# A change to a kernel

A Trainium2 kernel in Tile for eight cores. Each change is traced through the code before it is run; then its result is given, and at the end why.

## The inputs

From the reference program:

~~~python
D_MODEL = 1024
BATCH = 1
SEQ = 512
DEPTH = 1
CHUNK = 64
EPS = 1e-6
LRU_WIDTH = D_MODEL
LRU_HEADS = 8
LRU_HEAD_DIM = LRU_WIDTH // LRU_HEADS
LRU_CONV = 4
LRU_C = 8.0
CONV_WIDTH = D_MODEL
CONV_GROUPS = 8
CONV_K = 3
N_BRANCHES = 2
IN_COLS = 2 * LRU_WIDTH + 3 * CONV_WIDTH + N_BRANCHES * D_MODEL
PEER_HEADS = 8
PEER_NKEYS = 128
PEER_N = PEER_NKEYS * PEER_NKEYS
PEER_DKEY = 256
PEER_HALF = PEER_DKEY // 2
PEER_TOPK = 16
PEER_BLOCK = 128
kernel_name = "hybrid_rglru_shortconv_peer"
_drawn_inputs = setup_float32
def setup_float32(seed: int = 0) -> dict:
    key = jax.random.key(0)
    ks = jax.random.split(key, 20)
    f = jnp.float32
    L = DEPTH
    def nrm(k, shape, scale):
        return jax.random.normal(k, shape, f) * scale
    x = nrm(ks[0], (BATCH, SEQ, D_MODEL), 1.0)
    norm1_g = 1.0 + nrm(ks[1], (L, D_MODEL), 0.02)
    w_in = nrm(ks[2], (L, D_MODEL, IN_COLS), D_MODEL ** -0.5)
    conv_a_w = nrm(ks[3], (L, LRU_CONV, LRU_WIDTH), LRU_CONV ** -0.5)
    conv_a_b = nrm(ks[4], (L, LRU_WIDTH), 0.01)
    w_a = nrm(ks[5], (L, LRU_HEADS, LRU_HEAD_DIM, LRU_HEAD_DIM), LRU_HEAD_DIM ** -0.5)
    b_a = nrm(ks[6], (L, LRU_WIDTH), 0.01)
    w_x = nrm(ks[7], (L, LRU_HEADS, LRU_HEAD_DIM, LRU_HEAD_DIM), LRU_HEAD_DIM ** -0.5)
    b_x = nrm(ks[8], (L, LRU_WIDTH), 0.01)
    a_init = jax.random.uniform(ks[9], (L, LRU_WIDTH), f, 0.9, 0.999)
    sig = a_init ** (1.0 / LRU_C)
    lru_lambda = jnp.log(sig) - jnp.log1p(-sig)
    conv_b_w = nrm(ks[10], (L, CONV_K, CONV_WIDTH), CONV_K ** -0.5)
    w_out = nrm(ks[11], (L, D_MODEL, D_MODEL), D_MODEL ** -0.5)
    norm2_g = 1.0 + nrm(ks[12], (L, D_MODEL), 0.02)
    peer_wq = nrm(ks[13], (L, D_MODEL, PEER_HEADS * PEER_DKEY), D_MODEL ** -0.5)
    peer_subkeys = nrm(ks[14], (L, PEER_HEADS, 2, PEER_NKEYS, PEER_HALF), PEER_HALF ** -0.5)
    peer_u = nrm(ks[15], (L, PEER_N, D_MODEL), D_MODEL ** -0.5)
    peer_v = nrm(ks[16], (L, PEER_N, D_MODEL), PEER_HEADS ** -0.5)
    final_g = 1.0 + nrm(ks[17], (D_MODEL,), 0.02)
    return {"x": x, "norm1_g": norm1_g, "w_in": w_in, "conv_a_w": conv_a_w, "conv_a_b": conv_a_b,
            "w_a": w_a, "b_a": b_a, "w_x": w_x, "b_x": b_x, "lru_lambda": lru_lambda,
            "conv_b_w": conv_b_w, "w_out": w_out, "norm2_g": norm2_g, "peer_wq": peer_wq,
            "peer_subkeys": peer_subkeys, "peer_u": peer_u, "peer_v": peer_v, "final_g": final_g}
def setup_float32(seed=0):
    import zlib
    import numpy as np
    out = dict(_drawn_inputs(seed))
    spreads = {}
    factors = {'b_a': 51.297, 'b_x': 38.198, 'final_g': 8.238}
    for name, (base, spread) in spreads.items():
        noise = np.random.default_rng([zlib.crc32(name.encode()), seed]).standard_normal(out[name].shape)
        drawn = base * np.exp(spread * noise) if base else spread * noise
        out[name] = __import__('jax').numpy.asarray(drawn.astype(out[name].dtype))
    for name, factor in factors.items():
        out[name] = (out[name] * factor).astype(out[name].dtype)
    return out
def setup_inputs():
    return {k: jnp.asarray(v).astype(jnp.bfloat16) for k, v in setup_float32(0).items()}
~~~

## The kernel

This version passes the check below.

~~~python
from concourse import mybir
import concourse.bass as bass
from concourse.masks import make_identity
BF = mybir.dt.bfloat16
F32 = mybir.dt.float32
U32 = mybir.dt.uint32
A = mybir.AluOpType
AF = mybir.ActivationFunctionType
AX = mybir.AxisListType
GROUPS = [list(range(8))]
EPS = 1e-6
def input_shard_spec():
    a = ("core_a", "core_b", "hbm")
    return {
        "conv_a_w": (None, None, a),
        "conv_a_b": (None, a),
        "w_a": (None, a, None, None),
        "b_a": (None, a),
        "w_x": (None, a, None, None),
        "b_x": (None, a),
        "lru_lambda": (None, a),
        "conv_b_w": (None, None, a),
        "peer_wq": (None, None, a),
        "peer_subkeys": (None, a, None, None, None),
        "peer_u": (None, a, None),
        "peer_v": (None, a, None),
    }
def kernel(tc, ins, outs):
    nc = tc.nc
    pid = nc.sync.partition_id()
    out = outs[0][0]
    E = mybir.EngineType
    with tc.sbuf_pool(name="sb", bufs=1) as sb, tc.psum_pool(name="ps", bufs=1) as ps:
        mgr = [sb.tile([128, 8, 32], BF, name=f"mgr{h}") for h in range(2)]
        xall = [sb.tile([128, 8, 8, 32], BF, name=f"xall{h}") for h in range(2)]
        pk = [sb.tile([128, 96], BF, name=f"pk{h}") for h in range(2)]
        gt = [sb.tile([128, 8, 256], BF, name=f"gt{m}") for m in range(4)]
        orx = [sb.tile([64, 8, 256], BF, name=f"orx{m}") for m in range(3)]
        orl = [sb.tile([128, n], BF, name=f"orl{d}") for d, n in enumerate((512, 384, 128))]
        fin = [sb.tile([128, 1024], BF, name=f"fin{m}") for m in range(3)]
        fil = [sb.tile([128, 512], BF, name=f"fil{d}") for d in range(2)]
        shared = [t[:] for t in mgr + xall + pk + gt + orx + orl + fin + fil]
        with tc.collective(replica_groups=GROUPS, shared_outs=shared, sems=21) as cc:
            sems = list(cc.sems)
            def send(dst, src, **how):
                sem = sems.pop(0)
                inc = cc.remote_dma_broadcast_einops(dst, src, remote_sem=sem, **how)
                cc.wait_inc(sem, inc, acquire=[dst])
            K = dict(tc=tc, nc=nc, ins=ins, out=out, sb=sb, ps=ps, pid=pid, send=send, mgr=mgr,
                     xall=xall, pk=pk, gt=gt, orx=orx, orl=orl, fin=fin, fil=fil)
            with tc.manual_schedule(engines={E.PE, E.DVE, E.Activation, E.SP, E.Pool}):
                with tc.sbuf_pool(name="arena", bufs=1) as arena:
                    body(arena=arena, **K)
def rstd(nc, r, ms, nhalf, eps=EPS):
    nc.gpsimd.tensor_scalar(out=r, in0=ms, scalar1=eps, scalar2=None, op0=A.add)
    nc.gpsimd.tensor_tensor(out=r, in0=r, in1=nhalf[0 : r.shape[0], 0:1], op=A.pow)
class At:
    def __init__(self, arena, offset):
        self.arena, self.offset = arena, offset
    def tile(self, shape, dtype, name, bufs=1):
        n = {BF: 2, F32: 4, U32: 4}[dtype]
        for s in shape[1:]:
            n *= s
        n = (n + 31) // 32 * 32
        if not hasattr(self, "seen"):
            self.seen = {}
        if name not in self.seen:
            self.seen[name] = self.offset
            self.offset += n * bufs
        return self.arena.tile(shape, dtype, name=name, bufs=bufs, offset=self.seen[name])
def body(*, tc, nc, ins, out, sb, arena, ps, pid, send, mgr, xall, pk, gt, orx, orl, fin, fil):
    V, S, T, P = nc.vector, nc.scalar, nc.tensor, nc.gpsimd
    ld = nc.sync.dma_start
    a_x, a_w, a_v, ea = At(arena, 0), At(arena, 16384), At(arena, 30720), At(arena, 63488)
    def mm_tile(name="mm", bufs=4):
        return ps.tile([128, 512], F32, name=name, bufs=bufs)
    def tp_tile():
        return ps.tile([128, 8, 128], BF, name="tp", bufs=2)
    lam = ea.tile([1, 128], BF, name="lam")
    nc.scalar.dma_start(out=lam[:], in_=ins["lru_lambda"][:, :])
    a_g = At(arena, 47104)
    g1 = a_g.tile([128, 1024], BF, name="g1")
    nc.scalar.dma_start(out=g1[:], in_=ins["norm1_g"][0:1, :].broadcast_to([128, 1024]))
    rows = ea.tile([10, 128], BF, name="rows")
    nhalf = sb.tile([128, 1], F32, name="nhalf")
    P.memset(nhalf[:], -0.5)
    P.dma_start(out=rows[0:4], in_=ins["conv_a_w"][0])
    P.dma_start(out=rows[7:10], in_=ins["conv_b_w"][0])
    x = a_x.tile([128, 4, 1024], BF, name="x")
    xsrc = ins["x"][0].rearrange("(m p) d -> m p d", p=128)
    win = a_w.tile([128, 8, 7, 128], BF, name="win")
    wsrc = ins["w_in"][0].rearrange("(k p) (s c) -> s p k c", p=128, s=7)
    def ld_x(m):
        ld(out=x[:, m], in_=xsrc[m])
    def ld_w(s):
        ld(out=win[:, :, s], in_=wsrc[s][:, :, bass.ds(pid * 128, 128)])
    ld_x(0)
    ld_x(1)
    ld_w(0)
    ld_w(1)
    ld(out=rows[4:5], in_=ins["conv_a_b"][:, :])
    ld(out=rows[5:6], in_=ins["b_a"][:, :])
    ld(out=rows[6:7], in_=ins["b_x"][:, :])
    ld_x(2)
    wa = ea.tile([128, 2, 128], BF, name="wa")
    ld(out=wa[:, 0], in_=ins["w_a"][0, 0])
    ld(out=wa[:, 1], in_=ins["w_x"][0, 0])
    ld_x(3)
    for s in (4, 2, 3, 5, 6):
        ld_w(s)
    xo = ea.tile([128, 2, 256], BF, name="xo")
    for h in range(2):
        for b in range(4):
            for m in range(2):
                r = b * 32 + m * 16
                ld(out=xo[r : r + 16, h],
                   in_=ins["x"][0][bass.ds(pid * 16 + (2 * h + m) * 128, 16), b * 256 : b * 256 + 256])
    g2T = sb.tile([128, 8], BF, name="g2T")
    ld(out=g2T[:], in_=ins["norm2_g"][0].rearrange("(q k) -> q k", k=8))
    wout = a_v.tile([128, 8, 1024], BF, name="wout")
    wo_src = ins["w_out"][0].rearrange("(k p) d -> p k d", p=128)
    for q in range(4):
        ld(out=wout[:, 2 * q : 2 * q + 2], in_=wo_src[:, 2 * q : 2 * q + 2])
    usrc = ins["peer_u"][0].rearrange("(n i) (b c) -> b i n c", i=32, b=4)
    ur = {}
    def ld_u(e):
        ur[e] = a_v.tile([128, 8, 256], BF, name="ur", bufs=4)
        for b in range(4):
            ld(out=ur[e][b * 32 : b * 32 + 32], in_=usrc[b][:, 8 * e : 8 * e + 8])
    wq = sb.tile([128, 8, 256], BF, name="wq")
    sk = ea.tile([128, 2, 128], BF, name="sk")
    seen = sb.tile([1, 8], BF, name="seen")
    def hold(ap):
        ld(out=seen[:], in_=ap)
    ident = sb.tile([128, 128], BF, name="ident")
    make_identity(nc, ident[:])
    onesb = sb.tile([128, 128], BF, name="onesb")
    V.memset(onesb[:], 1.0)
    onesf = sb.tile([32, 128], F32, name="onesf")
    V.memset(onesf[:], 1.0)
    xap = ea.tile([128, 515], BF, name="xap")
    V.memset(xap[:, 0:3], 0.0)
    cvp = ea.tile([128, 514], BF, name="cvp")
    V.memset(cvp[:, 0:2], 0.0)
    wt = mm_tile("va", 2)
    def warm_up(n):
        for _ in range(n):
            T.matmul(wt[:, 0:128], lhsT=onesb[:], rhs=onesb[:], start=True, stop=True)
    warm_up(18)
    lt = mm_tile()
    T.matmul(lt[:, 0:1], lhsT=lam[:], rhs=onesb[0:1, 0:1], start=True, stop=True)
    sp = ea.tile([128, 1], F32, name="sp")
    S.activation(sp[:], lt[:, 0:1], AF.Softplus, scale=-1.0)
    c4 = ea.tile([128, 1], F32, name="c4")
    V.tensor_scalar(out=c4[:], in0=sp[:], scalar1=-4.0, scalar2=None, op0=A.mult)
    warm_up(28)
    warm = ea.tile([128, 1], F32, name="warm")
    ss = ea.tile([128, 4], F32, name="ss")
    mse = ea.tile([128, 4], F32, name="mse")
    xT = a_x.tile([128, 8, 512], BF, name="xT")
    junk = a_g.tile([128, 1024], BF, name="junk")
    xn, r1 = {}, {}
    def squares(m):
        S.activation(junk[:], x[:, m], AF.Square, scale=1.0 / 32, accum_out=ss[:, m : m + 1])
        r1[m] = mse[:, m : m + 1]
        rstd(nc, r1[m], ss[:, m : m + 1], nhalf)
    def gain(m):
        xn[m] = ea.tile([128, 1024], BF, name="xn", bufs=2)
        V.tensor_tensor(out=xn[m][:], in0=x[:, m], in1=g1[:], op=A.mult)
    def scale(m):
        for d in (0, 512):
            V.tensor_scalar(out=xn[m][:, d : d + 512], in0=xn[m][:, d : d + 512],
                            scalar1=r1[m], scalar2=None, op0=A.mult)
    flipped = {}
    def flip(m, eng):
        tp = flipped[m] = tp_tile()
        for k in range(8):
            T.transpose(tp[:, k], xn[m][:, k * 128 : k * 128 + 128], ident[:])
        if eng is not None:
            flip_out(m, eng)
    def flip_half(m, d, eng):
        dst = xT[:, d : d + 4, m * 128 : m * 128 + 128]
        (V.tensor_copy if eng is V else S.copy)(dst, flipped[m][:, d : d + 4])
    def flip_out(m, eng):
        flip_half(m, 0, eng)
        flip_half(m, 4, eng)
    def proj(s, h, acc):
        for k in range(8):
            T.matmul(acc, lhsT=win[:, k, s], rhs=xT[:, k, h * 256 : h * 256 + 256], start=k == 0,
                     stop=k == 7)
    def f32t(name):
        return ea.tile([128, 256], F32, name=name, bufs=1)
    def bft(name):
        return ea.tile([128, 256], BF, name=name, bufs=1)
    vec = sb.tile([128, 10], F32, name="vec")
    hb = ea.tile([128, 2], F32, name="hb")
    dg = ea.tile([128, 7, 128], BF, name="dg")
    def diag(*cols):
        for q, col in cols:
            V.tensor_scalar(out=dg[:, q], in0=ident[:], scalar1=vec[:, col : col + 1],
                            scalar2=None, op0=A.mult)
    def vectors():
        vt = tp_tile()
        T.transpose(vt[:, 0, 0:10], rows[:], ident[0:10, 0:10])
        V.tensor_copy(vec[:], vt[:, 0, 0:10])
        diag((0, 0), (1, 1), (2, 2), (3, 3))
        P.tensor_scalar(out=hb[:], in0=vec[:, 5:7], scalar1=0.5, scalar2=None, op0=A.mult)
    hh = ea.tile([128, 512], F32, name="hh")
    W = [dict() for _ in range(2)]
    def lru_conv(h):
        w, c = W[h], h * 256
        acc = mm_tile()
        for q in range(4):
            T.matmul(acc[:, 0:256], lhsT=dg[:, q], rhs=xap[:, c + q : c + q + 256], start=q == 0,
                     stop=q == 3)
        w["xc"] = bft(f"xc{h}")
        S.activation(w["xc"][:], acc[:, 0:256], AF.Identity, bias=vec[:, 4:5])
    def lru_gates(h):
        lru_gates_mm(h)
        lru_gates_dve(h)
    def lru_gates_mm(h):
        w = W[h]
        acc = mm_tile()
        for q in range(2):
            T.matmul(acc[:, q * 256 : q * 256 + 256], lhsT=wa[:, q], rhs=w["xc"][:], start=True,
                     stop=True)
        w["tr"], w["ti"] = f32t(f"tr{h}"), f32t(f"ti{h}")
        S.activation(w["tr"][:], acc[:, 0:256], AF.Tanh, scale=0.5, bias=hb[:, 0:1])
        w["tl"], w["al"] = f32t(f"tl{h}"), f32t(f"al{h}")
        S.activation(w["tl"][:], w["tr"][:], AF.Tanh, scale=c4[:], bias=c4[:])
        S.activation(w["al"][:], w["tr"][:], AF.Exp, scale=c4[:], bias=c4[:])
        S.activation(w["ti"][:], acc[:, 256:512], AF.Tanh, scale=0.5, bias=hb[:, 1:2])
    def lru_gates_dve(h):
        w = W[h]
        w["a2"] = f32t(f"a2{h}")
        V.tensor_tensor(out=w["a2"][:], in0=w["al"][:], in1=w["al"][:], op=A.mult)
        V.scalar_tensor_tensor(out=w["a2"][:], in0=w["a2"][:], scalar=1.0, in1=w["tl"][:],
                               op0=A.add, op1=A.mult)
        w["ix"] = f32t(f"ix{h}")
        V.scalar_tensor_tensor(out=w["ix"][:], in0=w["ti"][:], scalar=1.0, in1=w["xc"][:],
                               op0=A.add, op1=A.mult)
    def lru_root(h):
        w = W[h]
        w["sq"] = f32t(f"sq{h}")
        S.activation(w["sq"][:], w["a2"][:], AF.Sqrt, scale=-1.0)
    def lru_scan(h):
        w, c = W[h], h * 256
        V.scalar_tensor_tensor(out=w["ix"][:], in0=w["sq"][:], scalar=0.25, in1=w["ix"][:],
                               op0=A.mult, op1=A.mult)
        V.tensor_tensor_scan(hh[:, c : c + 256], w["al"][:], w["ix"][:],
                             0.0 if h == 0 else hh[:, c - 1 : c], A.mult, A.add)
    pga = ps.tile([128, 512], F32, name="va", bufs=2)
    def gate_in(h):
        w, c = W[h], h * 256
        proj(1, h, pga[:, c : c + 256])
    def gate_poly(h):
        w, c = W[h], h * 256
        w["g3"], w["th"], w["ga"] = f32t(f"g3{h}"), f32t(f"th{h}"), f32t(f"ga{h}")
        V.tensor_copy(w["ga"][:], pga[:, c : c + 256])
        V.tensor_tensor(out=w["g3"][:], in0=w["ga"][:], in1=w["ga"][:], op=A.mult)
        V.tensor_scalar(out=w["g3"][:], in0=w["g3"][:], scalar1=0.044715, scalar2=1.0, op0=A.mult,
                        op1=A.add)
        V.tensor_tensor(out=w["g3"][:], in0=w["g3"][:], in1=w["ga"][:], op=A.mult)
    def gate_tanh(h):
        w = W[h]
        S.activation(w["th"][:], w["g3"][:], AF.Tanh, scale=0.7978845608028654)
    def gate_out(h):
        w = W[h]
        V.scalar_tensor_tensor(out=w["g3"][:], in0=w["th"][:], scalar=1.0, in1=w["ga"][:],
                               op0=A.add, op1=A.mult)
    def xa_in(h):
        acc = mm_tile()
        proj(0, h, acc[:, 0:256])
        S.copy(xap[:, 3 + h * 256 : 259 + h * 256], acc[:, 0:256])
    def cv_in(h):
        cv_in_c(h)
        cv_in_v(h)
    def cv_in_c(h):
        w, c = W[h], h * 256
        acc = mm_tile()
        proj(4, h, acc[:, 0:256])
        w["cb"] = bft(f"cb{h}")
        S.copy(w["cb"][:], acc[:, 0:256])
    def cv_in_v(h):
        w, c = W[h], h * 256
        acc = mm_tile()
        proj(2, h, acc[:, 0:256])
        V.tensor_tensor(out=cvp[:, 2 + c : 258 + c], in0=acc[:, 0:256], in1=w["cb"][:], op=A.mult)
    def cv_conv(h):
        w, c = W[h], h * 256
        w["py"] = mm_tile("va", 2) if h == 0 else mm_tile()
        for q in range(3):
            T.matmul(w["py"][:, 0:256], lhsT=dg[:, 4 + q], rhs=cvp[:, c + q : c + q + 256],
                     start=q == 0, stop=q == 2)
    def cv_out(h):
        w = W[h]
        acc = mm_tile()
        proj(3, h, acc[:, 0:256])
        w["bb"] = bft(f"bb{h}")
        S.copy(w["bb"][:], acc[:, 0:256])
        w["yb"] = f32t(f"yb{h}")
    def cv_mul(h):
        w = W[h]
        V.tensor_tensor(out=w["yb"][:], in0=w["py"][:, 0:256], in1=w["bb"][:], op=A.mult)
    def sig(h, s):
        w = W[h]
        acc = mm_tile()
        proj(s, h, acc[:, 0:256])
        w[s] = f32t(f"sg{s}{h}")
        S.activation(w[s][:], acc[:, 0:256], AF.Tanh, scale=0.5)
    def merge_a(h):
        w = W[h]
        V.scalar_tensor_tensor(out=w["g3"][:], in0=w[5][:], scalar=1.0, in1=w["g3"][:], op0=A.add,
                               op1=A.mult)
    def merge_h(h):
        w, c = W[h], h * 256
        V.tensor_tensor(out=w["g3"][:], in0=w["g3"][:], in1=hh[:, c : c + 256], op=A.mult)
    def merge(h):
        w, c = W[h], h * 256
        V.scalar_tensor_tensor(out=w["yb"][:], in0=w[6][:], scalar=1.0, in1=w["yb"][:], op0=A.add,
                               op1=A.mult)
        mg = ea.tile([128, 8, 32], BF, name="mg", bufs=2)
        V.tensor_tensor(out=mg[:].rearrange("p s (m i) -> p m s i", m=2),
                        in0=w["g3"][:].rearrange("p (m s i) -> p m s i", m=2, s=8),
                        in1=w["yb"][:].rearrange("p (m s i) -> p m s i", m=2, s=8), op=A.add)
        send(mgr[h][:], mg[:], rearrange="R p S f -> S p R f")
        hold(mg[0:1, 0, 0:8])
    uT = sb.tile([128, 4, 16, 128, 2], BF, name="uT")
    def uflip(e):
        src = ur[e // 2][:, e % 2 * 4 : e % 2 * 4 + 4].rearrange("p n c -> p (n c)").bitcast(U32)
        V.transpose(
            out=uT[:, :, e].rearrange("p k n r -> p k (n r)").bitcast(U32).rearrange(
                "p k (n i) -> p k n i", i=32),
            in_=src.rearrange("p (n j k) -> p k n j", n=4, k=4))
    skT = sb.tile([128, 2, 128], BF, name="skT")
    def kflip():
        tp = tp_tile()
        for hf in range(2):
            T.transpose(tp[:, hf], sk[:, hf], ident[:])
        V.tensor_copy(skT[:], tp[:, 0:2])
    xoT = ea.tile([128, 8, 64], BF, name="xoT")
    def oflip():
        V.transpose(out=xoT[:].rearrange("p k (h t) -> p h k t", h=2),
                    in_=xo[:].rearrange("p h (j k) -> p h k j", k=8))
    hh2 = [sb.tile([128, 8, 32], BF, name=f"hh2{h}") for h in range(2)]
    g2b = g2T[:].unsqueeze(2).broadcast_to([128, 8, 32])
    def wo_mm(h):
        w = W[h]
        acc = mm_tile()
        w["wo"] = acc[:, 0:256].rearrange("p (k t) -> p k t", t=32)
        for k in range(8):
            for r in range(8):
                T.matmul(w["wo"][:, k], lhsT=wout[:, r].rearrange("p (q k) -> p k q", k=8)[:, k],
                         rhs=mgr[h][:, r], start=r == 0, stop=r == 7)
    a_ns = At(arena, 0), At(arena, 8192)
    def norm2(h):
        w = W[h]
        hT = a_ns[h].tile([128, 8, 32], F32, name=f"hT{h}")
        V.scalar_tensor_tensor(out=hT[:], in0=w["wo"], scalar=0.5,
                               in1=xoT[:, :, h * 32 : h * 32 + 32], op0=A.mult, op1=A.add)
        hsq = a_ns[h].tile([128, 8, 32], BF, name=f"hsq{h}")
        V.tensor_tensor(out=hsq[:], in0=hT[:], in1=hT[:], op=A.mult)
        hg = a_ns[h].tile([128, 8, 32], F32, name=f"hg{h}")
        V.tensor_tensor(out=hg[:], in0=hT[:], in1=g2b, op=A.mult)
        w["hT"], w["hsq"], w["hg"] = hT, hsq, hg
    def norm2_sum(h, inside):
        w = W[h]
        hT, hsq = w["hT"], w["hsq"]
        sm = mm_tile()
        for k in range(8):
            T.matmul(sm[0:32, 0:1], lhsT=hsq[:, k], rhs=onesb[:, 0:1], start=k == 0, stop=k == 7)
        ms2 = a_ns[h].tile([32, 2], F32, name=f"ms2{h}")
        V.tensor_scalar(out=ms2[:, 0:1], in0=sm[0:32, 0:1], scalar1=1.0 / 1024, scalar2=None,
                        op0=A.mult)
        r2 = ms2[:, 1:2]
        rstd(nc, r2, ms2[:, 0:1], nhalf)
        inside()
        dr = a_ns[h].tile([32, 32], F32, name=f"dr{h}")
        V.tensor_scalar(out=dr[:], in0=ident[0:32, 0:32], scalar1=r2, scalar2=None,
                        op0=A.mult)
        w["dr"] = dr
    def norm2_out(h):
        w = W[h]
        hT, hg, dr = w["hT"], w["hg"], w["dr"]
        bc = mm_tile()
        T.matmul(bc[:, 0:32], lhsT=onesf[:], rhs=dr[:], start=True, stop=True)
        xs = a_ns[h].tile([128, 8, 32], BF, name=f"xs{h}")
        V.tensor_tensor(out=xs[:], in0=hg[:],
                        in1=bc[:, 0:32].unsqueeze(1).broadcast_to([128, 8, 32]), op=A.mult)
        send(xall[h][:].rearrange("p r k f -> p r (k f)"), xs[:].rearrange("p k f -> p (k f)"),
             repeat="R p f -> S p R f")
        hold(xs[0:1, 0, 0:8])
        V.tensor_copy(hh2[h][:], hT[:])
    qT = [sb.tile([128, 2, 2, 128], BF, name=f"qT{h}") for h in range(2)]
    def query(h):
        acc = mm_tile()
        for hf in range(2):
            o = acc[:, hf * 256 : hf * 256 + 256]
            for k in range(8):
                T.matmul(o, lhsT=wq[:, k, hf * 128 : hf * 128 + 128], rhs=xall[h][:, :, k, :],
                         start=k == 0, stop=k == 7)
        for hf in range(2):
            o = acc[:, hf * 256 : hf * 256 + 256]
            S.copy(qT[h][:, hf].rearrange("p m (r i) -> p m r i", i=16),
                   o.rearrange("p (r m i) -> p m r i", r=8, m=2))
    def scores(h):
        sc = mm_tile()[:].rearrange("p (m f n) -> p m f n", m=2, f=2)
        for m in range(2):
            for hf in range(2):
                T.matmul(sc[:, m, hf], lhsT=qT[h][:, hf, m], rhs=skT[:, hf], start=True, stop=True)
        return sc
    a_k = At(arena, 16384)
    def best16(rows):
        for s, t, x, rest in rows:
            V.max(t[:, 0:8], s)
        for s, t, x, rest in rows:
            V.match_replace(rest[:], t[:, 0:8], s, -3.0e38)
        for s, t, x, rest in rows:
            V.max_index(x[:, 0:8], t[:, 0:8], s)
        for s, t, x, rest in rows:
            V.max(t[:, 8:16], rest[:])
        for s, t, x, rest in rows:
            V.max_index(x[:, 8:16], t[:, 8:16], rest[:])
    def topk(h, sc):
        top = sb.tile([128, 2, 2, 16], F32, name="top", bufs=2)
        idx = sb.tile([128, 2, 2, 16], U32, name="idx", bufs=2)
        rows = [(sc[:, m, f], top[:, m, f], idx[:, m, f],
                 a_k.tile([128, 128], F32, name=f"rest{m}{f}")) for m in range(2)
                for f in range(2)]
        best16(rows)
        return top, idx
    def topk_pairs(top, idx):
        idf = sb.tile([128, 2, 2, 16], F32, name="idf", bufs=1)
        V.tensor_scalar(out=idf[:, :, 0], in0=idx[:, :, 0], scalar1=128.0, scalar2=None, op0=A.mult)
        V.tensor_copy(idf[:, :, 1], idx[:, :, 1])
        cand = sb.tile([128, 2, 64], F32, name="cand", bufs=1)
        code = sb.tile([128, 2, 64], F32, name="code", bufs=1)
        for dst, src in ((cand, top), (code, idf)):
            for lo, a0, na, nb in ((0, 0, 1, 16), (16, 1, 3, 8), (40, 4, 4, 4), (56, 8, 8, 1)):
                sh = [128, 2, na, nb]
                V.tensor_tensor(
                    out=dst[:, :, lo : lo + na * nb].rearrange("p m (a b) -> p m a b", b=nb),
                    in0=src[:, :, 0, a0 : a0 + na].unsqueeze(3).broadcast_to(sh),
                    in1=src[:, :, 1, 0:nb].unsqueeze(2).broadcast_to(sh), op=A.add)
        best = sb.tile([128, 2, 16], F32, name="best", bufs=1)
        pos = sb.tile([128, 2, 16], U32, name="pos", bufs=1)
        best16([(cand[:, m], best[:, m], pos[:, m],
                 a_k.tile([128, 128], F32, name=f"rest{m}0")[:, 0:64]) for m in range(2)])
        sh = [128, 2, 16]
        dl = sb.tile(sh, F32, name="dl", bufs=1)
        V.tensor_tensor(out=dl[:], in0=best[:], in1=best[:, :, 0:1].broadcast_to(sh),
                        op=A.subtract)
        th = sb.tile(sh, F32, name="th", bufs=1)
        return dict(dl=dl, th=th, pos=pos, code=code)
    def topk_exp(w):
        S.activation(w["th"][:], w["dl"][:], AF.Tanh, scale=0.5)
    def topk_codes(w):
        sh, pos, code, th = [128, 2, 16], w["pos"], w["code"], w["th"]
        posb = sb.tile(sh, BF, name="posb", bufs=1)
        V.tensor_copy(posb[:], pos[:])
        eq = a_k.tile([128, 2, 64, 16], BF, name="eq")
        prd = a_k.tile([128, 2, 64, 16], F32, name="prd")
        pc = sb.tile(sh, F32, name="pc", bufs=1)
        for m in (1, 0):
            V.tensor_tensor(out=eq[:, m], in0=iot[:, 0:64],
                            in1=posb[:, m].unsqueeze(1).broadcast_to([128, 64, 16]),
                            op=A.is_equal)
            (P if m else V).tensor_tensor(
                out=prd[:, m], in0=eq[:, m],
                in1=code[:, m].unsqueeze(2).broadcast_to([128, 64, 16]), op=A.mult)
        for m in range(2):
            V.tensor_reduce(out=pc[:, m], in_=prd[:, m].rearrange("p c k -> p k c"), axis=AX.X,
                            op=A.add)
        pci = sb.tile([128, 2, 2, 16], U32, name="pci", bufs=1)
        ijg = sb.tile([128, 2, 3, 16], BF, name="ijg", bufs=2)
        V.tensor_copy(pci[:, 0], pc[:])
        V.tensor_scalar(out=pci[:, 1], in0=pci[:, 0], scalar1=127, scalar2=None,
                        op0=A.bitwise_and)
        V.tensor_scalar(out=pci[:, 0], in0=pci[:, 0], scalar1=7, scalar2=None,
                        op0=A.logical_shift_right)
        V.tensor_copy(ijg[:, :, 0:2].rearrange("p m c k -> p c m k"), pci[:])
        den = sb.tile(sh, F32, name="den", bufs=1)
        V.tensor_scalar(out=den[:], in0=th[:], scalar1=-1.0, scalar2=1.0, op0=A.mult, op1=A.add)
        rden = sb.tile(sh, F32, name="rden", bufs=1)
        V.reciprocal(rden[:], den[:])
        ex = sb.tile(sh, F32, name="ex", bufs=1)
        V.scalar_tensor_tensor(out=ex[:], in0=th[:], scalar=1.0, in1=rden[:], op0=A.add,
                               op1=A.mult)
        zz = sb.tile([128, 2], F32, name="zz", bufs=1)
        V.tensor_reduce(out=zz[:], in_=ex[:], axis=AX.X, op=A.add)
        rz = sb.tile([128, 2], F32, name="rz", bufs=1)
        V.reciprocal(rz[:], zz[:])
        V.tensor_tensor(out=ijg[:, :, 2], in0=ex[:], in1=rz[:].unsqueeze(2).broadcast_to(sh),
                        op=A.mult)
        return ijg
    def picks(h, ijg):
        tq = tp_tile()
        for m in range(2):
            T.transpose(tq[0:48, m], ijg[:, m].rearrange("p c k -> p (c k)"), ident[:])
        psd = sb.tile([48, 8, 2, 16], BF, name="psd", bufs=2)
        S.copy(psd[:].rearrange("p s m i -> p m s i"),
               tq[0:48, 0:2].rearrange("p m (s i) -> p m s i", i=16))
        if h == 0:
            hold(psd[0:1, 0, 0, 0:8])
        send(pk[h][:], psd[:].rearrange("p s m i -> p s (m i)"),
             rearrange="R (c k) S f -> S (R k) (c f)", sizes={"c": 3})
    la = At(arena, 63488)
    onehot = {}
    def gates(m):
        ijg = pk[m // 2][:].rearrange("p (c m i) -> p c m i", m=2, c=3)[:, :, m % 2]
        bc = lambda c: ijg[:, c].unsqueeze(1).broadcast_to([128, 128, 16])
        oa = la.tile([128, 128, 16], BF, name="oa", bufs=2)
        ob = la.tile([128, 128, 16], BF, name="ob", bufs=2)
        V.tensor_tensor(out=ob[:], in0=iot[:], in1=bc(1), op=A.is_equal)
        V.tensor_tensor(out=oa[:], in0=iot[:], in1=bc(0), op=A.is_equal)
        (P if m % 2 else V).tensor_tensor(out=oa[:], in0=oa[:], in1=bc(2), op=A.mult)
        onehot[m] = oa, ob
    gss = {}
    def gmat(m, qs=range(4)):
        oa, ob = onehot[m]
        if m not in gss:
            gss[m] = la.tile([128, 8, 16, 16], BF, name="gs", bufs=2)
        gs = gss[m]
        for q in qs:
            gp = mm_tile()[:].rearrange("p (t i) -> p t i", t=4)
            for t in range(4):
                T.matmul(gp[:, t], lhsT=ob[:, :, 4 * q + t], rhs=oa[:, :, 4 * q + t],
                         start=True, stop=True)
            S.copy(gs[:, :, :, 4 * q : 4 * q + 4].rearrange("p s i t -> p t (s i)"), gp)
        if qs[-1] == 3:
            send(gt[m][:], gs[:].rearrange("p s i t -> p s (i t)"),
                 rearrange="R p S f -> S p R f")
    act = [At(arena, 8192 * h).tile([128, 16, 256], BF, name=f"act{h}") for h in range(2)]
    def ublock(h, e):
        acc = mm_tile()
        for q in range(2):
            for k in range(8):
                T.matmul(acc[:, q * 256 : q * 256 + 256], lhsT=uT[:, k // 2, e + q, :, k % 2],
                         rhs=xall[h][:, :, k, :], start=k == 0, stop=k == 7)
        S.activation(act[h][:, e : e + 2].rearrange("p e t -> p (e t)"), acc[:],
                     AF.Gelu_apprx_tanh)
    hps = {}
    def gated(m):
        hp = la.tile([128, 16, 128], BF, name="hp", bufs=3)
        V.tensor_tensor(
            out=hp[:].rearrange("p e (r i) -> p e r i", i=16),
            in0=act[m // 2][:].rearrange("p e (r m i) -> p e r m i", r=8, m=2)[:, :, :, m % 2],
            in1=gt[m][:].rearrange("p r (e i) -> p e r i", i=16), op=A.mult)
        hps[m] = hp
    def vblock(m, inside):
        hp = hps[m]
        os = la.tile([128, 1024], BF, name="os", bufs=2)
        acc = [mm_tile("va", 2) if m % 2 == 0 else mm_tile() for _ in range(2)]
        for e in range(16):
            for d in range(2):
                T.matmul(acc[d][:], lhsT=hp[:, e], rhs=v[e // 8][:, e % 8, d * 512 : d * 512 + 512],
                         start=e == 0, stop=e == 15)
            inside(e)
        S.copy(os[:, 0:512], acc[0][:])
        V.tensor_copy(os[:, 512:1024], acc[1][:])
        send(orx[m][:], os[:], rearrange="R (S i) (c f) -> S (c i) R f", sizes={"c": 4})
    PARTS = (0, 512), (512, 384), (896, 128)
    def vblock_last(m, inside):
        hp = hps[m]
        os = la.tile([128, 1024], BF, name="os", bufs=2)
        for d, (c, n) in enumerate(PARTS):
            acc = mm_tile()
            for e in range(16):
                T.matmul(acc[:, 0:n], lhsT=hp[:, e], rhs=v[e // 8][:, e % 8, c : c + n],
                         start=e == 0, stop=e == 15)
                inside(d, e)
            S.copy(os[:, c : c + n], acc[:, 0:n])
            send(orl[d][:], os[:, c : c + n], rearrange="R (S i) f -> S (R i) f")
        hold(os[0:1, 1016:1024])
    ys = {}
    a_y = At(arena, 16384)
    def resid(m, d):
        if m not in ys:
            ys[m] = [mm_tile() for _ in range(2)]
        c = m % 2 * 16
        o = ys[m][d][0:16].rearrange("p (q k) -> p k q", k=8)
        for k in range(8):
            T.matmul(o[:, k], lhsT=hh2[m // 2][:, k, c : c + 16],
                     rhs=ident[:, d * 64 : d * 64 + 64], start=k == 0, stop=False,
                     skip_group_check=True)
    fin_t = {}
    def fin_sum(m, d):
        if d == 0:
            fin_t[m] = (a_y.tile([16, 1024], BF, name="yo"), a_y.tile([16, 1024], F32, name="yg"),
                        la.tile([16, 5], F32, name="s3"), a_y.tile([16, 512], BF, name="yj"))
        yo, yg, s3, yj = fin_t[m]
        c, n = PARTS[d]
        y = ys[m][c // 512][0:16, c % 512 : c % 512 + n]
        T.matmul(y, lhsT=sel[:], rhs=orl[d][:], start=False, stop=True, skip_group_check=True)
        S.activation(yj[:, 0:n], y, AF.Square, scale=1.0 / 32, accum_out=s3[:, d : d + 1])
        V.tensor_tensor(out=yg[:, c : c + n], in0=y, in1=gf[:, c : c + n], op=A.mult)
        if d == 1:
            P.tensor_scalar(out=s3[:, 3:4], in0=s3[:, 0:1], scalar1=s3[:, 1:2], scalar2=EPS,
                            op0=A.add, op1=A.add)
    def fin_out(m):
        yo, yg, s3, yj = fin_t[m]
        r3 = s3[:, 4:5]
        S.activation(r3, s3[:, 2:3], AF.Sqrt, bias=s3[:, 3:4])
        V.reciprocal(r3, r3)
        for a, b in (0, 512), (512, 640):
            V.tensor_scalar(out=yo[:, a:b], in0=yg[:, a:b], scalar1=r3, scalar2=None, op0=A.mult)
        S.activation(yo[:, 640:1024], yg[:, 640:1024], AF.Copy, scale=r3)
        for d in range(2):
            send(fil[d][:], yo[:, d * 512 : d * 512 + 512], repeat="R i f -> S (R i) f")
        for d in range(2):
            ld(out=out[m * 128 : m * 128 + 128, d * 512 : d * 512 + 512], in_=fil[d][:])
    hr = {}
    dummy = sb.tile([16, 1], F32, name="dummy")
    def hflip(h):
        ht = la.tile([128, 256], BF, name="ht", bufs=2)
        V.transpose(out=ht[:].rearrange("p (j k) -> p k j", k=8),
                    in_=hh2[h][:])
        for m in range(2 * h, 2 * h + 2):
            if m < 3:
                hr[m] = la.tile([64, 256], BF, name="hr", bufs=3)
                for c in range(4):
                    r = c * 32 + m % 2 * 16
                    ld(out=hr[m][c * 16 : c * 16 + 16], in_=ht[r : r + 16])
    def row_sum(m):
        y = a_y.tile([64, 256], F32, name="ry", bufs=2)
        V.tensor_reduce(out=y[:], in_=orx[m][:].rearrange("p r f -> p f r"), axis=AX.X, op=A.add)
        V.tensor_tensor(out=y[:], in0=y[:], in1=hr[m][:], op=A.add)
        yj = a_y.tile([64, 256], BF, name="rj", bufs=2)
        sq = la.tile([64, 3], F32, name="rsq", bufs=2)
        S.activation(yj[:], y[:], AF.Square, scale=1.0 / 32, accum_out=sq[:, 0:1])
        V.tensor_tensor(out=y[:], in0=y[:], in1=gfc[:], op=A.mult)
        fin_t[m] = y, sq
    def row_out(m):
        y, sq = fin_t[m]
        o = mm_tile()
        T.matmul(o[0:64, 0:1], lhsT=selc[:], rhs=sq[:, 0:1], start=True, stop=True)
        V.tensor_scalar(out=sq[:, 1:2], in0=o[0:64, 0:1], scalar1=EPS, scalar2=None, op0=A.add)
        P.tensor_tensor(out=sq[:, 2:3], in0=sq[:, 1:2], in1=nhalf[0:64], op=A.pow)
        yo = a_y.tile([64, 256], BF, name="ro", bufs=2)
        V.tensor_scalar(out=yo[:], in0=y[:], scalar1=sq[:, 2:3], scalar2=None, op0=A.mult)
        send(fin[m][:], yo[:], repeat="R (c i) f -> S (R i) (c f)", sizes={"c": 4})
        if m < 2:
            store(m)
    def store(m):
        ld(out=out[m * 128 : m * 128 + 128, :], in_=fin[m][:])
    squares(0)
    squares(1)
    S.activation(warm[:], sp[:], AF.Exp, scale=-1.0)
    gain(0)
    gain(1)
    scale(0)
    flip(0, None)
    scale(1)
    flip(1, None)
    for m in range(2):
        flip_half(m, 0, V)
        flip_half(m, 4, S)
    squares(2)
    xa_in(0)
    gain(2)
    vectors()
    gate_in(0)
    squares(3)
    scale(2)
    lru_conv(0)
    flip(2, None)
    gain(3)
    diag((4, 7), (5, 8), (6, 9))
    lru_gates_mm(0)
    iot = sb.tile([128, 128, 16], BF, name="iot")
    scale(3)
    P.iota(iot[:], [[1, 128], [0, 16]], base=0, channel_multiplier=0,
           allow_small_or_imprecise_dtypes=True)
    cv_in_c(0)
    gate_poly(0)
    gate_tanh(0)
    flip(3, None)
    lru_gates_dve(0)
    cv_in_v(0)
    flip_out(2, V)
    lru_root(0)
    cv_out(0)
    cv_conv(0)
    lru_scan(0)
    gate_out(0)
    flip_out(3, V)
    cv_mul(0)
    sig(0, 5)
    merge_a(0)
    merge_h(0)
    sig(0, 6)
    merge(0)
    xa_in(1)
    ld_u(0)
    ld_u(1)
    ld(out=wq[:], in_=ins["peer_wq"][0].rearrange("(q k) c -> q k c", k=8))
    ld(out=sk[:], in_=ins["peer_subkeys"][0, 0].rearrange("h n k -> n h k"))
    ld_u(2)
    gate_in(1)
    gate_poly(1)
    lru_conv(1)
    cv_in_c(1)
    oflip()
    cv_in_v(1)
    wo_mm(0)
    norm2(0)
    lru_gates_mm(1)
    cv_out(1)
    norm2_sum(0, lambda: uflip(0))
    gate_tanh(1)
    cv_conv(1)
    sig(1, 5)
    uflip(1)
    norm2_out(0)
    lru_gates_dve(1)
    lru_root(1)
    sig(1, 6)
    kflip()
    uflip(2)
    ld_u(3)
    query(0)
    lru_scan(1)
    gate_out(1)
    merge_a(1)
    merge_h(1)
    cv_mul(1)
    merge(1)
    uflip(3)
    ld_u(4)
    sc0 = scores(0)
    ublock(0, 0)
    uflip(4)
    uflip(5)
    t0 = topk(0, sc0)
    ld_u(5)
    ld_u(6)
    ublock(0, 2)
    wo_mm(1)
    norm2(1)
    uflip(6)
    uflip(7)
    ublock(0, 4)
    w0 = topk_pairs(*t0)
    norm2_sum(1, lambda: uflip(8))
    ublock(0, 6)
    norm2_out(1)
    ld_u(7)
    uflip(9)
    uflip(10)
    uflip(11)
    sel = sb.tile([128, 16], BF, name="sel")
    with nc.allow_low_precision(reason="0/1 sums are exact"):
        V.tensor_reduce(out=sel[:], in_=ident[:].rearrange("p (r i) -> p i r", i=16),
                        axis=AX.X, op=A.add)
    selc = sb.tile([64, 64], F32, name="selc")
    V.tensor_copy(selc[:].rearrange("p (c i) -> p c i", c=4),
                  sel[0:64].unsqueeze(1).broadcast_to([64, 4, 16]))
    ublock(0, 8)
    for e in range(12, 16):
        uflip(e)
    topk_exp(w0)
    v = [At(arena, 30720 + 16384 * n).tile([128, 8, 1024], BF, name=f"v{n}") for n in range(2)]
    vsrc = ins["peer_v"][0].rearrange("(e j) d -> j e d", j=128)
    def ld_v(e):
        ld(out=v[e // 8][:, e % 8 : e % 8 + 2], in_=vsrc[:, e : e + 2])
    hold(uT[0:1, 0, 15, 0:4].rearrange("p a b -> p (a b)"))
    for e in range(0, 8, 2):
        ld_v(e)
    ijg0 = topk_codes(w0)
    ublock(0, 10)
    query(1)
    sc1 = scores(1)
    t1 = topk(1, sc1)
    ublock(0, 12)
    w1 = topk_pairs(*t1)
    ublock(0, 14)
    picks(0, ijg0)
    topk_exp(w1)
    ijg1 = topk_codes(w1)
    for e in range(8, 16, 2):
        ld_v(e)
    gf = a_y.tile([16, 1024], BF, name="gf")
    ld(out=gf[:], in_=ins["final_g"][:].rearrange("(o d) -> o d", o=1).broadcast_to([16, 1024]))
    gfc = a_y.tile([64, 256], BF, name="gfc")
    for c in range(4):
        ld(out=gfc[c * 16 : c * 16 + 16],
           in_=ins["final_g"][c * 256 : c * 256 + 256].rearrange("(o d) -> o d", o=1).broadcast_to(
               [16, 256]))
    for p in range(8):
        ublock(1, 2 * p)
        if p == 0:
            gates(0)
            gates(1)
        if p == 2:
            picks(1, ijg1)
        if p == 3:
            hflip(0)
            hflip(1)
        if p >= 4:
            gmat(p // 2 - 2, range(p % 2 * 2, p % 2 * 2 + 2))
    gates(2)
    gated(0)
    gates(3)
    gated(1)
    def under_gates(e):
        if 4 <= e < 8:
            gmat(2, range(e - 4, e - 3))
        if e >= 12:
            gmat(3, range(e - 12, e - 11))
    vblock(0, under_gates)
    gated(2)
    def under_rows(m):
        def inside(e):
            if e == 3:
                row_sum(m)
            if e == 13:
                row_out(m)
        return inside
    vblock(1, under_rows(0))
    gated(3)
    vblock(2, under_rows(1))
    def under(d, e):
        if (d, e) == (0, 3):
            row_sum(2)
        if (d, e) == (1, 7):
            row_out(2)
        if (d, e) == (1, 8):
            S.activation(dummy[:], nhalf[0:16], AF.Sqrt, scale=-1.0)
        if (d, e) == (2, 8):
            resid(3, 0)
    vblock_last(3, under)
    store(2)
    fin_sum(3, 0)
    resid(3, 1)
    fin_sum(3, 1)
    fin_sum(3, 2)
    fin_out(3)
~~~

## The check

Each version is built for the chip and then run in the instruction-level simulator with its race detector on. The run must end, and the outputs must be finite and agree with the reference within bounds. A version can fail by a data race, a semaphore race, a deadlock, NaN or inf, wrong values, a read of memory that it has not written, or a refusal by the build. The simulator fills memory that was never written with NaN and refuses most reads of bytes that still belong to an earlier tile. Tile gives a tile its slot at its first write; tiles of one tag take their slots in the order in which the code first writes them, while other ready work may be reordered; a deadlock over slots is found when the kernel is built.

## Change 1, to the kernel above

~~~diff
--- before.py
+++ after.py
@@ -108,13 +108,9 @@
     ld_x(3)
     for s in (4, 2, 3, 5, 6):
         ld_w(s)
-    xo = ea.tile([128, 2, 256], BF, name="xo")
-    for h in range(2):
-        for b in range(4):
-            for m in range(2):
-                r = b * 32 + m * 16
-                ld(out=xo[r : r + 16, h],
-                   in_=ins["x"][0][bass.ds(pid * 16 + (2 * h + m) * 128, 16), b * 256 : b * 256 + 256])
+    xo = ea.tile([64, 1024], BF, name="xo")
+    for m in range(4):
+        ld(out=xo[m * 16 : m * 16 + 16], in_=ins["x"][0][bass.ds(pid * 16 + m * 128, 16), :])
     g2T = sb.tile([128, 8], BF, name="g2T")
     ld(out=g2T[:], in_=ins["norm2_g"][0].rearrange("(q k) -> q k", k=8))
     wout = a_v.tile([128, 8, 1024], BF, name="wout")
@@ -340,8 +336,11 @@
         V.tensor_copy(skT[:], tp[:, 0:2])
     xoT = ea.tile([128, 8, 64], BF, name="xoT")
     def oflip():
-        V.transpose(out=xoT[:].rearrange("p k (h t) -> p h k t", h=2),
-                    in_=xo[:].rearrange("p h (j k) -> p h k j", k=8))
+        tp = tp_tile()
+        for k in range(8):
+            T.transpose(tp[:, k, 0:64], xo[:].rearrange("p (q k) -> p k q", k=8)[:, k],
+                        ident[0:64, 0:64])
+        S.copy(xoT[:], tp[:, :, 0:64])
     hh2 = [sb.tile([128, 8, 32], BF, name=f"hh2{h}") for h in range(2)]
     g2b = g2T[:].unsqueeze(2).broadcast_to([128, 8, 32])
     def wo_mm(h):
@@ -390,7 +389,7 @@
         send(xall[h][:].rearrange("p r k f -> p r (k f)"), xs[:].rearrange("p k f -> p (k f)"),
              repeat="R p f -> S p R f")
         hold(xs[0:1, 0, 0:8])
-        V.tensor_copy(hh2[h][:], hT[:])
+        P.tensor_copy(hh2[h][:], hT[:])
     qT = [sb.tile([128, 2, 2, 128], BF, name=f"qT{h}") for h in range(2)]
     def query(h):
         acc = mm_tile()
@@ -429,19 +428,28 @@
                 for f in range(2)]
         best16(rows)
         return top, idx
+    SLOTS = (0, 0, 1, 16), (16, 1, 3, 8), (40, 4, 4, 4), (56, 8, 8, 1)
+    first = sb.tile([128, 16, 16], BF, name="first")
+    dd = sb.tile([128, 2, 2, 16], BF, name="dd")
+    idp = sb.tile([128, 2, 17], BF, name="idp")
+    def slot_tables():
+        last = 0
+        for lo, a0, na, nb in SLOTS:
+            P.iota(first[:, a0 : a0 + na], [[nb, na], [0, 16]], base=lo, channel_multiplier=0,
+                   allow_small_or_imprecise_dtypes=True)
+            P.memset(dd[:, :, 1, a0 : a0 + 1], float(lo - last))
+            if na > 1:
+                P.memset(dd[:, :, 1, a0 + 1 : a0 + na], float(nb))
+            last = lo + (na - 1) * nb
+        P.memset(idp[:, :, 0:1], 0.0)
     def topk_pairs(top, idx):
-        idf = sb.tile([128, 2, 2, 16], F32, name="idf", bufs=1)
-        V.tensor_scalar(out=idf[:, :, 0], in0=idx[:, :, 0], scalar1=128.0, scalar2=None, op0=A.mult)
-        V.tensor_copy(idf[:, :, 1], idx[:, :, 1])
         cand = sb.tile([128, 2, 64], F32, name="cand", bufs=1)
-        code = sb.tile([128, 2, 64], F32, name="code", bufs=1)
-        for dst, src in ((cand, top), (code, idf)):
-            for lo, a0, na, nb in ((0, 0, 1, 16), (16, 1, 3, 8), (40, 4, 4, 4), (56, 8, 8, 1)):
-                sh = [128, 2, na, nb]
-                V.tensor_tensor(
-                    out=dst[:, :, lo : lo + na * nb].rearrange("p m (a b) -> p m a b", b=nb),
-                    in0=src[:, :, 0, a0 : a0 + na].unsqueeze(3).broadcast_to(sh),
-                    in1=src[:, :, 1, 0:nb].unsqueeze(2).broadcast_to(sh), op=A.add)
+        for lo, a0, na, nb in SLOTS:
+            sh = [128, 2, na, nb]
+            V.tensor_tensor(
+                out=cand[:, :, lo : lo + na * nb].rearrange("p m (a b) -> p m a b", b=nb),
+                in0=top[:, :, 0, a0 : a0 + na].unsqueeze(3).broadcast_to(sh),
+                in1=top[:, :, 1, 0:nb].unsqueeze(2).broadcast_to(sh), op=A.add)
         best = sb.tile([128, 2, 16], F32, name="best", bufs=1)
         pos = sb.tile([128, 2, 16], U32, name="pos", bufs=1)
         best16([(cand[:, m], best[:, m], pos[:, m],
@@ -451,34 +459,38 @@
         V.tensor_tensor(out=dl[:], in0=best[:], in1=best[:, :, 0:1].broadcast_to(sh),
                         op=A.subtract)
         th = sb.tile(sh, F32, name="th", bufs=1)
-        return dict(dl=dl, th=th, pos=pos, code=code)
+        return dict(dl=dl, th=th, pos=pos, idx=idx)
     def topk_exp(w):
         S.activation(w["th"][:], w["dl"][:], AF.Tanh, scale=0.5)
     def topk_codes(w):
-        sh, pos, code, th = [128, 2, 16], w["pos"], w["code"], w["th"]
+        sh, pos, idx, th = [128, 2, 16], w["pos"], w["idx"], w["th"]
+        ijg = sb.tile([128, 2, 3, 16], BF, name="ijg", bufs=2)
+        V.tensor_copy(idp[:, :, 1:17], idx[:, :, 0])
+        ib = sb.tile(sh, BF, name="ib", bufs=1)
+        V.tensor_copy(ib[:], idx[:, :, 1])
         posb = sb.tile(sh, BF, name="posb", bufs=1)
         V.tensor_copy(posb[:], pos[:])
-        eq = a_k.tile([128, 2, 64, 16], BF, name="eq")
-        prd = a_k.tile([128, 2, 64, 16], F32, name="prd")
-        pc = sb.tile(sh, F32, name="pc", bufs=1)
-        for m in (1, 0):
-            V.tensor_tensor(out=eq[:, m], in0=iot[:, 0:64],
-                            in1=posb[:, m].unsqueeze(1).broadcast_to([128, 64, 16]),
-                            op=A.is_equal)
-            (P if m else V).tensor_tensor(
-                out=prd[:, m], in0=eq[:, m],
-                in1=code[:, m].unsqueeze(2).broadcast_to([128, 64, 16]), op=A.mult)
+        V.tensor_tensor(out=dd[:, :, 0], in0=idp[:, :, 1:17], in1=idp[:, :, 0:16], op=A.subtract)
+        ge = a_k.tile([128, 2, 16, 16], BF, name="ge")
+        prd = a_k.tile([128, 2, 2, 16, 16], BF, name="prd")
+        V.tensor_tensor(out=ge[:], in0=posb[:].unsqueeze(2).broadcast_to([128, 2, 16, 16]),
+                        in1=first[:].unsqueeze(1).broadcast_to([128, 2, 16, 16]), op=A.is_ge)
         for m in range(2):
-            V.tensor_reduce(out=pc[:, m], in_=prd[:, m].rearrange("p c k -> p k c"), axis=AX.X,
+            V.tensor_tensor(out=prd[:, m], in0=ge[:, m].unsqueeze(1).broadcast_to([128, 2, 16, 16]),
+                            in1=dd[:, m].unsqueeze(3).broadcast_to([128, 2, 16, 16]), op=A.mult)
+        ab = sb.tile([128, 2, 2, 16], F32, name="ab", bufs=1)
+        V.tensor_reduce(out=ab[:].rearrange("p m c k -> p (m c) k"),
+                        in_=prd[:].rearrange("p m c a k -> p (m c) k a"), axis=AX.X, op=A.add)
+        V.tensor_tensor(out=posb[:], in0=posb[:], in1=ab[:, :, 1], op=A.subtract)
+        V.tensor_copy(ijg[:, :, 0], ab[:, :, 0])
+        V.tensor_tensor(out=ge[:], in0=posb[:].unsqueeze(2).broadcast_to([128, 2, 16, 16]),
+                        in1=iot[:, 0:16].unsqueeze(1).broadcast_to([128, 2, 16, 16]),
+                        op=A.is_equal)
+        V.tensor_tensor(out=ge[:], in0=ge[:], in1=ib[:].unsqueeze(3).broadcast_to([128, 2, 16, 16]),
+                        op=A.mult)
+        with nc.allow_low_precision(reason="one index below 128"):
+            V.tensor_reduce(out=ijg[:, :, 1], in_=ge[:].rearrange("p m b k -> p m k b"), axis=AX.X,
                             op=A.add)
-        pci = sb.tile([128, 2, 2, 16], U32, name="pci", bufs=1)
-        ijg = sb.tile([128, 2, 3, 16], BF, name="ijg", bufs=2)
-        V.tensor_copy(pci[:, 0], pc[:])
-        V.tensor_scalar(out=pci[:, 1], in0=pci[:, 0], scalar1=127, scalar2=None,
-                        op0=A.bitwise_and)
-        V.tensor_scalar(out=pci[:, 0], in0=pci[:, 0], scalar1=7, scalar2=None,
-                        op0=A.logical_shift_right)
-        V.tensor_copy(ijg[:, :, 0:2].rearrange("p m c k -> p c m k"), pci[:])
         den = sb.tile(sh, F32, name="den", bufs=1)
         V.tensor_scalar(out=den[:], in0=th[:], scalar1=-1.0, scalar2=1.0, op0=A.mult, op1=A.add)
         rden = sb.tile(sh, F32, name="rden", bufs=1)
@@ -696,6 +708,8 @@
     ld(out=wq[:], in_=ins["peer_wq"][0].rearrange("(q k) c -> q k c", k=8))
     ld(out=sk[:], in_=ins["peer_subkeys"][0, 0].rearrange("h n k -> n h k"))
     ld_u(2)
+    ld_u(3)
+    slot_tables()
     gate_in(1)
     gate_poly(1)
     lru_conv(1)
@@ -717,7 +731,6 @@
     sig(1, 6)
     kflip()
     uflip(2)
-    ld_u(3)
     query(0)
     lru_scan(1)
     gate_out(1)
@@ -726,14 +739,13 @@
     cv_mul(1)
     merge(1)
     uflip(3)
-    ld_u(4)
     sc0 = scores(0)
     ublock(0, 0)
     uflip(4)
     uflip(5)
     t0 = topk(0, sc0)
+    ld_u(4)
     ld_u(5)
-    ld_u(6)
     ublock(0, 2)
     wo_mm(1)
     norm2(1)
@@ -741,10 +753,11 @@
     uflip(7)
     ublock(0, 4)
     w0 = topk_pairs(*t0)
+    ld_u(6)
+    ld_u(7)
     norm2_sum(1, lambda: uflip(8))
     ublock(0, 6)
     norm2_out(1)
-    ld_u(7)
     uflip(9)
     uflip(10)
     uflip(11)
~~~

### Trace

1. Hunks in order.
   - `xo` becomes `[64, 1024]` with four loads on `nc.sync`.
   - `oflip` becomes eight PE transposes into a `tp` tile plus `S.copy`.
   - The `hh2` copy moves from `V` to `P`.
   - The new table `first` and parts of `dd` and `idp` are written on Pool.
   - `topk_pairs` loses `idf` and `code`.
   - `topk_codes` is rewritten with `ge`, `prd`, `ab` and `ib`.
   - `ld_u(3)` to `ld_u(7)` move, and `slot_tables()` is called after `ld_u`.

2. `xo` contents. Load m fills partitions m*16 to m*16+15 with tokens `pid*16 + m*128 + i`: m=0 gives rows 0-15, m=2 gives 32-47, m=3 gives 48-63. All 64 partitions and 1024 columns are written. The old layout put token (2h+m)*16+i at xoT column h*32+m*16+i, which is the same number.

3. `oflip` values. `xo[:].rearrange("p (q k) -> p k q", k=8)[:, k]` is [64, 128] with element q*8+k. Its transpose gives `tp[q, k, t]` = xo[t, q*8+k]. The old form gave partition b*32+j and source column b*256+j*8+k = 8*(b*32+j)+k, so q = b*32+j. The two agree, and `norm2` reads `xoT[:, :, h*32 : h*32+32]` as before.

4. Legality of those transposes. The identity is `ident[0:64, 0:64]` for a 64-row input, and the output is bf16 [128, 64] in one 2048-byte bank. The Trainium skill's PSUM page says 2-byte transposes write aligned pairs: 64 is even, and each start k*256 bytes is word-aligned, so every element lands at its address. Each transpose clears the bank's bits but not its data, and nothing accumulates there. `S.copy` reads PSUM in bf16, which ScalarE may do, and writes SBUF.

5. Does the additional `tp` user deadlock with two slots? First writes are flip0 s0, flip1 s1, vectors s0, flip2 s1, flip3 s0, oflip s1, kflip s0, picks0 s1, picks1 s0. oflip needs `flip_out(2, V)`, kflip needs `flip_out(3, V)`, and picks0 needs the `S.copy` of `xoT`. Each stands earlier in the code and waits on nothing later, so there is no cycle.

6. `P.tensor_copy(hh2[h][:], hT[:])` has two SBUF operands, which Pool may access. Readers of `hh2` are `hflip` on V and `resid` on PE, ordered through the tile. `hT0` sits at arena 0, where `act[0]` is first written by `ublock(0, 0)`, so that activation now waits on a Pool copy. The copy stands in `norm2_out(0)`, earlier, and reads hT, written in `norm2`. For h=1, `act[1]` at 8192 is first written in `ublock(1, 0)`, after `norm2_out(1)`. No loop closes.

7. `slot_tables`, run by hand with `last = 0`.
   - (0,0,1,16): first[0]=0, dd1[0]=0, last=0.
   - (16,1,3,8): first[1..3]=16,24,32; dd1=16,8,8; last=32.
   - (40,4,4,4): first=40,44,48,52; dd1=8,4,4,4; last=52.
   - (56,8,8,1): first=56..63; dd1=4, then seven ones.

   Prefix sums of dd1 equal `first`: at a=2, 24; at a=15, 63. All 16 entries are written. Integers to 63 are exact in bf16.

8. `idp` columns: `P.memset(idp[:, :, 0:1], 0.0)` and `V.tensor_copy(idp[:, :, 1:17], idx[:, :, 0])` cover all 17. `dd[:, :, 0]` takes 1:17 minus 0:16, differences within -127..127 and exact. Thus every half of `dd` is written before the multiply. The second `topk_codes` rewrites 1:17 only, and column 0 is still zero.

9. Shapes. `ge` is [128,2,16,16], from posb over a and first over m. `prd[:, m]` is [2,16,16] from `ge[:, m]` broadcast over c and `dd[:, m]` broadcast over k. `(m c)` merges: strides 512 and 256 with c count 2. Every operand has at most three free dimensions. `ab` is F32 [128,2,2,16], written whole through `p (m c) k`.

10. Values. For pos=27, ge is true at a=0..2; the sums give idx0[2] and 24; posb becomes 3. Candidate 27 is 16+1*8+3, row a=2, b=3: correct. For pos=0 only a=0 holds, giving idx0[0], 0 and b=0. For pos=63 the sum is 63 and b=0, row 15: correct. The second `ge` selects b through `iot[:, 0:16]`, whose row n holds n, multiplied by `ib`, and sums one nonzero value below 128 into bf16 inside `allow_low_precision`. Columns 0 and 1 of `ijg` match the old shift and mask; column 2 is untouched.

11. Are single-buffered values overwritten early? `pos`, `ib`, `posb`, `ge` and `prd` belong to w0 until `topk_codes(w0)`, which stands before `topk_pairs(*t1)`. `idx` now lives longer but has two slots for two calls. `top` also has two.

12. Arena under `a_k`: the four rest tiles occupy 16384-18432, `ge` 1024 bytes to 19456, `prd` 2048 bytes to 21504, below `wout`/`v` at 30720. `gf` and `gfc` reuse 16384-18944 only after `topk_codes(w1)`, by tile release.

13. `ur` slots, four of 4096 bytes at 47104-63488. `ld_u(3)` takes the fourth slot with no wait. `ld_u(4)` needs uflip 0,1; `ld_u(5)` needs 2,3; `ld_u(6)` needs 4,5; `ld_u(7)` needs 6,7. All precede their loads in code. `uflip(8)` reads ur[4], loaded after t0, and `uflip(14)` reads ur[7], loaded before `norm2_sum(1, ...)`. Could SP block a `hold` that V needs? V needs only loads already issued, and SP waits only on earlier flips.

14. Space, bytes per partition.
    - `ea`: 45568 with the additional 1024 for `xo`, ending at 109056; `la` needs 43616, so `ea` sets the arena.
    - Shared tiles: 1024+8192+384+16384+12288+2048+6144+2048 = 48512.
    - Remaining `sb`: 51072, where 1056 was added (512+128+96+64+256) and 1152 removed.
    - Total 208640 against about 208 KiB, so about 4,200 bytes remain.

    PSUM stays at 4+2+2 banks.

15. Pool to Pool: the Trainium skill's GPSIMD page warns that consecutive Pool instructions do not order different cores. `slot_tables` reads nothing, and its writes are disjoint, so that hazard is absent. V's reads of its tables are cross-engine tile dependencies.

16. No fault was found. The riskiest new access is the bf16 decomposition reading `dd` and `idp`, written by two engines; it closes with `P.memset(idp[:, :, 0:1], 0.0)` and the prefix sums of step 7. The forecast is that the version passes.

Verdict before the run: it passes the check (chance of passing: 90 in 100).

### Result

The version passed the check.

## Why change 1 passed

A near version deadlocked:

~~~text
concourse.bass_interp.DeadlockException: Deadlock detected!
Tile act0_260 (needed by I-770, InstActivation from kernel.py::551) is waiting for a slot of tag 'offset=0 bytes=8192 bufs=1 align_bytes=32' of pool 'arena' (bufs=1); live tiles on the bytes of that tag's free slots: hT0_624.
Tile mm_984 (needed by I-985, InstMatmult from kernel.py::383) is waiting for a slot of tag 'mm' (without tag= or offset=, a tile's tag is its name) of pool 'ps' (bufs=4); all of that tag's slots are held by mm_753, mm_809, mm_900, mm_966.
If the tiles on a line above must be live at the same time, raise bufs= for their tag or give some of them another tag.
[cut]
~~~

From that version to this one:

~~~diff
--- before.py
+++ after.py
@@ -109,8 +109,7 @@
     for s in (4, 2, 3, 5, 6):
         ld_w(s)
-    xo = ea.tile([128, 2, 256], BF, name="xo")
+    xo = ea.tile([64, 1024], BF, name="xo")
     for m in range(4):
-        ld(out=xo[:].rearrange("(b m i) h c -> b m i h c", b=4, m=2)[:, m % 2, :, m // 2],
-           in_=ins["x"][0][bass.ds(pid * 16 + m * 128, 16), :].rearrange("i (b c) -> b i c", b=4))
+        ld(out=xo[m * 16 : m * 16 + 16], in_=ins["x"][0][bass.ds(pid * 16 + m * 128, 16), :])
     g2T = sb.tile([128, 8], BF, name="g2T")
     ld(out=g2T[:], in_=ins["norm2_g"][0].rearrange("(q k) -> q k", k=8))
@@ -338,6 +337,9 @@
     xoT = ea.tile([128, 8, 64], BF, name="xoT")
     def oflip():
-        V.transpose(out=xoT[:].rearrange("p k (h t) -> p h k t", h=2),
-                    in_=xo[:].rearrange("p h (j k) -> p h k j", k=8))
+        tp = tp_tile()
+        for k in range(8):
+            T.transpose(tp[:, k, 0:64], xo[:].rearrange("p (q k) -> p k q", k=8)[:, k],
+                        ident[0:64, 0:64])
+        S.copy(xoT[:], tp[:, :, 0:64])
     hh2 = [sb.tile([128, 8, 32], BF, name=f"hh2{h}") for h in range(2)]
     g2b = g2T[:].unsqueeze(2).broadcast_to([128, 8, 32])
@@ -388,6 +390,5 @@
              repeat="R p f -> S p R f")
         hold(xs[0:1, 0, 0:8])
-    def hh2_out(h):
-        V.tensor_copy(hh2[h][:], W[h]["hT"][:])
+        P.tensor_copy(hh2[h][:], hT[:])
     qT = [sb.tile([128, 2, 2, 128], BF, name=f"qT{h}") for h in range(2)]
     def query(h):
@@ -771,6 +772,4 @@
     for e in range(12, 16):
         uflip(e)
-    hh2_out(0)
-    hh2_out(1)
     topk_exp(w0)
     v = [At(arena, 30720 + 16384 * n).tile([128, 8, 1024], BF, name=f"v{n}") for n in range(2)]
~~~

The riskiest edit is the last read of `hT0`. `act0` takes 8192 bytes at arena offset 0, where `hT0` lies, and `ublock(0, 0)` writes `act0` first. That activation therefore waits until every reader of `hT0` has finished. The line that keeps this right is `P.tensor_copy(hh2[h][:], hT[:])` inside `norm2_out`: for h=0 it stands before `ublock(0, 0)`, and its data comes from `norm2(0)`.

The near version had moved that read to `hh2_out(0)`, after the last `uflip(e)` loop. Its message names both ends: `act0_260` waits on `hT0_624`, and `mm_984` finds all four `mm` slots held. The numbers count tiles and instructions in code order: `mm_753` stands sixteen matmuls before I-770, and `mm_966` stands sixteen matmuls and an activation before `mm_984`. Counted so, the holders are the accumulators of `ublock(0, 0)`, `(0, 2)`, `(0, 4)` and `(0, 6)`, whose activations queue behind the first. The blocked matmul is the `bc` matmul of `norm2_out(1)`: the diff puts the `repeat=` line of `norm2_out` at 388, so line 383 is `T.matmul(bc[:, 0:32], ...)`, and `norm2_out(0)` stands before I-770. DVE waits there for `bc`, ahead of `hh2_out(0)`, which closes the loop.

The deciding rule, from the message, is that a tile waits for live tiles on its bytes. The earlier kernel was protected by the same position, with the copy on V. That Pool rather than V is needed here is not shown. `hT1` was no part of the cycle: `act[1]` is first written in `ublock(1, 0)`, after `hh2_out(1)`.

On a chip. No chip run of this version is shown, and a pass in the simulator leaves that open.

The trace in hindsight. The forecast was right. Step 6 decided it: it named `hT0` under `act[0]` and found the copy earlier in the code. Step 16 ranked the bf16 tables as riskiest, while the near run shows the copy's place was the sharper risk.

Step 1 is false in "`ld_u(3)` to `ld_u(7)` move": `ld_u(5)` stays in place, and the other four move. Step 13 is false in "SP waits only on earlier flips": `hold(mg[...])` and `hold(xs[...])` wait for DVE's merge and norm results, and `ld_v` waits for PE's reads of `wout`. Its conclusion stands. Step 12 is false for `gf`: of the `a_k` tiles it shares bytes only with the rest tiles, last read in `topk_pairs(*t1)`, so its release does not depend on `topk_codes(w1)`; of the two, only `gfc` lies on `ge`, which `topk_codes(w1)` reads last.

Recounted, the space sums hold: 109056+48512+51072 = 208640, leaving about 4,200. The result settles the `tp` slots, the load order and the space.

To carry over. When a tile's last read is moved, compare its new place with the first write of the next tile on the same bytes: in this fixed engine order it must not stand behind work that needs slots held by that write's successors.
